# A change to a kernel

A Trainium2 kernel in Tile. Each change is traced through the code before it is run; then its result is given, and at the end why.

## The inputs

From the reference program:

~~~python
D_MODEL = 1024
BATCH = 1
SEQ = 256
DEPTH = 1
MEM_LEN = 256
DA_HEADS = 4
DA_HEAD_DIM = 64
DA_V_DIM = 2 * DA_HEAD_DIM
DA_QK_WIDTH = DA_HEADS * 2 * DA_HEAD_DIM
DA_WIDTH = DA_HEADS * DA_V_DIM
RW_HEADS = 4
RW_HEAD_DIM = 64
RW_WIDTH = RW_HEADS * RW_HEAD_DIM
RW_DECAY_LORA = 64
RW_AAA_LORA = 64
RW_GATE_LORA = 128
RW_COLS = 3 * RW_WIDTH + RW_DECAY_LORA + RW_AAA_LORA + RW_GATE_LORA
MEM_HEADS = 4
MEM_HEAD_DIM = 64
MEM_WIDTH = MEM_HEADS * MEM_HEAD_DIM
D_MIX = DA_WIDTH + RW_WIDTH + MEM_WIDTH
D_IN = 2 * DA_QK_WIDTH + DA_WIDTH + RW_COLS + MEM_WIDTH
Q_BLOCK = 128
N_GROUPS = 4
EXPERTS_PER_GROUP = 4
N_EXPERTS = N_GROUPS * EXPERTS_PER_GROUP
TOP_K_IN_GROUP = 2
D_EXPERT = 512
RMS_EPS = 1e-6
RW_GN_EPS = 64e-5
MASK_VALUE = -1e30
DEPTH_2 = 2
HEAD_DIM = 64
N_HEADS = D_MODEL // HEAD_DIM
A_HEADS = N_HEADS // 2
A_BRANCHES = ((128, 1), (512, 4), (2048, 16))
B_HEADS = N_HEADS - A_HEADS
B_Q_RANK = D_MODEL // 4
IDX_HEADS = 8
IDX_DIM = 32
TOPK_MAX = 256
def setup_inputs(seed=0):
    out = dict(first_inputs(seed))
    for name, value in second_inputs(seed + 1).items():
        if name != "x":
            out[name + "_2"] = value
    return out
def setup_inputs(seed=0):
    import zlib
    import numpy as np
    out = dict(_drawn_inputs(seed))
    spreads = {}
    factors = {'da_lambda_q2': 2.722,
     'da_lambda_k2': 22.514,
     'rw_w2': 22.561,
     'rw_k_k': 23.313,
     'rw_k_a': 3.92,
     'rw_gn_w': 18.435,
     'rw_gn_b': 29.231,
     'mem_norm': 7.357,
     'mem_q_norm': 7.652,
     'mem_k_norm': 8.0,
     'b_group_router': 15.965,
     'b_expert_router': 30.75,
     'final_g_2': 23.823,
     'hyb_cq_g_2': 49.007,
     'swa_sinks_2': 11.321,
     'da_q_norm': 8.0,
     'da_k_norm': 5.717,
     'da_lambda_q1': 46.376,
     'da_lambda_k1': 64.0,
     'da_subln': 6.274,
     'ffn_norm': 6.031,
     'norm_g_2': 2.695,
     'rel_bias_table_2': 3.867}
    for name, (base, spread) in spreads.items():
        noise = np.random.default_rng([zlib.crc32(name.encode()), seed]).standard_normal(out[name].shape)
        drawn = base * np.exp(spread * noise) if base else spread * noise
        out[name] = jnp.asarray(drawn.astype(out[name].dtype))
    for name, factor in factors.items():
        out[name] = (out[name] * factor).astype(out[name].dtype)
    return out
~~~

## The kernel

This version passes the check below. Parts that the changes do not touch are left out, as marked.

~~~python
import itertools
import math
from contextlib import ExitStack, contextmanager
import numpy as np
import concourse.bacc as _bacc
import concourse.bass as bass
import concourse.tile as _tile
from concourse import mybir
from concourse.bass_utils import run_bass_kernel_spmd as _run
F32 = mybir.dt.float32
F32R = mybir.dt.float32r
BF16 = mybir.dt.bfloat16
I32 = mybir.dt.int32
U32 = mybir.dt.uint32
AF = mybir.ActivationFunctionType
OP = mybir.AluOpType
AX = mybir.AxisListType
PSUM = bass.MemoryType.PSUM
DRAM = bass.MemoryType.DRAM
T = 256
D = 1024
# ... lines 22 to 24 left out
class Net:
    def __init__(self, ctx, tc, I):
        self.ctx, self.tc, self.nc, self.I = ctx, tc, tc.nc, I
        nc = self.nc
        self.const = ctx.enter_context(tc.tile_pool(name="const", bufs=1))
        self.wk = ctx.enter_context(tc.tile_pool(name="wk", bufs=2))
        self.dram = ctx.enter_context(tc.tile_pool(name="dram", bufs=1, space=DRAM))
        self.raw0 = ctx.enter_context(tc.tile_pool(name="raw0", bufs=RAW))
        self.ahead, self.lo = [], nc.vector
        self.n = 0
        self.setup()
    def nm(self, s):
        self.n += 1
        return f"{s}_{self.n}"
# ... lines 39 to 45 left out
    def acc(self):
        return self.bank("acc")
    def trp(self):
        return self.bank("tr")
# ... lines 50 to 53 left out
        self.ident = self.const.tile([128, 128], F32, name="ident")
        nc.gpsimd.memset(self.ident, 1.0)
        nc.gpsimd.affine_select(self.ident, self.ident, pattern=[[-1, 128]], compare_op=OP.is_equal,
                                fill=0.0, base=0, channel_multiplier=1)
# ... lines 58 to 61 left out
    def col(self, name, i=0, n=1):
        o = COLS[name][0]
        return self.cols[:, o + i:o + i + n]
    def load(self, src, pieces=1):
        if self.ahead:
            return self.ahead.pop(0)
        r = next(self.ring).tile([128, 4096], F32, name=self.nm("raw"), tag="raw")
# ... lines 69 to 80 left out
    def mm3(self, out, a, b, start, stop):
        mm = self.nc.tensor.matmul
        mm(out, a[0], b[0], start=start, stop=False)
        mm(out, a[0], b[1], start=False, stop=False)
        mm(out, a[1], b[0], start=False, stop=stop)
    def rstd(self, ss, eps, out=None):
        r = self.wk.tile([128, ss.shape[-1]], F32, name=self.nm("rstd"), tag="rstd", bufs=8) if out is None else out
        self.nc.gpsimd.tensor_scalar(r, ss, eps, None, OP.add)
        self.nc.gpsimd.tensor_tensor(r, r, self.mhalf.to_broadcast(list(r.shape)), OP.pow)
        return r
    def prep(self, h, gain, into=None):
        nc = self.nc
        xh, xl = into or (self.wk.tile([128, 8, T], F32R, name=self.nm(n), tag=n, bufs=1) for n in ("xh", "xl"))
        for t in range(2):
            for a in range(2):
                ps = self.trp()
                for i in range(4):
                    k = a * 4 + i
                    nc.tensor.transpose(ps[:, i * 128:(i + 1) * 128], h[t][:, k * 128:(k + 1) * 128], self.ident)
                p3 = ps.rearrange("p (k t) -> p k t", k=4)
                xf = self.wk.tile([128, 4, 128], F32, name=self.nm("xf"), tag="xf")
                g = self.col(gain, a * 4, 4)
                nc.vector.tensor_tensor(xf, p3, g.unsqueeze(2).to_broadcast([128, 4, 128]), OP.mult)
                dh = xh[:, a * 4:a * 4 + 4, t * 128:(t + 1) * 128]
                dl = xl[:, a * 4:a * 4 + 4, t * 128:(t + 1) * 128]
                nc.scalar.copy(dh, xf)
                (nc.vector if a else nc.gpsimd).tensor_tensor(dl, xf, dh.bitcast(F32), OP.subtract)
        rs = []
        for t in range(2):
            sq = self.wk.tile([128, D], BF16, name=self.nm("sq"), tag="sq", bufs=1)
            ss = self.wk.tile([128, 1], F32, name=self.nm("ss"), tag="ss", bufs=4)
            nc.scalar.activation(sq, h[t], AF.Square, scale=1.0 / 32, accum_out=ss)
            rs.append(self.rstd(ss, 1e-6))
        return xh, xl, rs
# ... lines 115 to 134 left out
    def weights(self, extra, nsplit):
        with ExitStack() as st:
            pools = [self.raw0] * RAW
            if extra:
                pools += [st.enter_context(self.tc.tile_pool(name=self.nm("raw"), bufs=extra))] * extra
            if nsplit:
                self.wsp = st.enter_context(self.tc.tile_pool(name=self.nm("wsp"), bufs=nsplit))
            self.ring = itertools.cycle(pools)
            yield
# ... lines 144 to 150 left out
    def ffn(self, h, idx):
        nc = self.nc
        xh, xl, rs = self.prep(h, f"ffn_g{idx}")
# ... lines 154 to 156 left out
        for j in range(6):
# ... lines 158 to 167 left out
            for t in range(2):
# ... lines 169 to 175 left out
                p3 = ps[:, :n].rearrange("p (k t) -> p k t", t=128)
# ... lines 177 to 179 left out
        src = [wsrc[11 + b][:, :(4 if b < 5 else 2) * 1024] for b in range(6)]
        return self.project_back(src, hh, hl, h, range(22), TAILS[idx], scale=0.5)
# ... lines 182 to 185 left out
        ps = self.trp()
# ... lines 187 to 191 left out
    def load_bias(self, h0):
        b = self.ph.tile([128, 4, T], F32, name=self.nm("bias"), tag="bias", bufs=2)
        v = self.bvec
        src = bass.AP(v.tensor, v.offset + h0 * BL, [[1, 128], [BL, 4], [1, T]])
        self.nc.scalar.dma_start(b, src)
        return b
    def row_bc(self, cols):
        nc = self.nc
        ps = self.trp()
        for t in range(2):
            nc.tensor.transpose(ps[:, t * 128:(t + 1) * 128], cols[t].to_broadcast([128, 128]), self.ident)
        bc = self.wk.tile([128, T], F32, name=self.nm("bc"), tag="bc", bufs=2)
# ... lines 204 to 207 left out
        ps = [self.split(w[:, k * n:min(k + kk, nk) * n]) for k in range(0, nk, kk)]
# ... lines 209 to 218 left out
    def projT(self, get, xh, xl, nk=8, c0=0):
        ps = self.acc()
# ... lines 221 to 223 left out
    def projN(self, get, c0, n, xh, xl, first=False):
# ... lines 225 to 230 left out
    def attn_scores(self, qT, kT, biases, sink=None, raw=False):
        nc, wk = self.nc, self.ph
        out, dens = [], []
        for e in range(2):
# ... lines 235 to 239 left out
            nm = wk.tile([128, 2], F32, name=self.nm("nm"), tag="nm", bufs=4)
            den = wk.tile([128, 2], F32, name=self.nm("den"), tag="den", bufs=4)
            for b, sl in ((0, slice(0, 128)), (1, slice(128, 384))):
                nc.vector.tensor_tensor_reduce(s[:, sl], ps[:, sl], biases[e][b], -1.0, 3.0e38, OP.add, OP.min,
                                               nm[:, b:b + 1])
                nc.scalar.activation(s[:, sl], s[:, sl], AF.Exp, bias=nm[:, b:b + 1], scale=-1.0,
                                     accum_out=den[:, b:b + 1])
            if sink is not None:
                es = wk.tile([128, 2], F32, name=self.nm("es"), tag="es", bufs=4)
# ... lines 249 to 257 left out
    def attn_out(self, s2, v, vcol, oh, ol, j):
        nc, wk = self.nc, self.ph
        po = self.acc()
        for e in range(2):
            r = slice(64 * e, 64 * e + 64)
            pt = self.trp()
# ... lines 264 to 279 left out
    def project_back(self, wsrc, xh, xl, h, order, tail, scale=None, tags=("acc",) * 4):
# ... lines 281 to 284 left out
        for b, src in enumerate(wsrc):
# ... lines 286 to 316 left out
    def swa(self, h):
        nc = self.nc
        W = self.I["swa"]
        xh, xl, rs = self.prep(h, "swa_g")
        bc = self.row_bc(rs)
# ... lines 322 to 345 left out
    def hyb(self, h):
        nc, wk = self.nc, self.ph
        W = self.I["hyb"]
# ... lines 349 to 352 left out
        xh, xl, rs = self.prep(h, "hyb_g")
        bc = self.row_bc(rs)
# ... lines 355 to 360 left out
        for t in range(2):
            sq = self.wk.tile([128, D], BF16, name=self.nm("sq"), tag="sq", bufs=1)
            ss = self.wk.tile([128, 1], F32, name=self.nm("ss"), tag="ss", bufs=4)
# ... lines 364 to 370 left out
            p3 = ps[:, :256].rearrange("p (k t) -> p k t", k=2)
            xf = self.wk.tile([128, 4, 128], F32, name=self.nm("xf"), tag="xf")
# ... lines 373 to 392 left out
        for hd in range(8):
# ... lines 394 to 400 left out
            rl = wk.tile([128, 384], F32, name=self.nm("rl"), tag="sc", bufs=4)
# ... lines 402 to 408 left out
        for b, sl, _ in blocks:
# ... lines 410 to 445 left out
    def mixers(self, x):
        nc, wk = self.nc, self.ph
        c1 = wk.tile([128, NC1], F32, name="c1", tag="c1", bufs=1)
        self.c1 = c1
        self.cm = self.const.tile([128, NCM], F32, name="cm")
        xh, xl, rs = self.prep(x, "attn_g")
        bc = self.row_bc(rs)
        W = self.I["win"]
        nc.scalar.dma_start(self.cm, self.I["colsm"])
        rw = self.rwkv_inputs(W, xh, xl, bc)
# ... lines 456 to 502 left out
        for t in range(2):
# ... lines 504 to 507 left out
            p3 = ps[:, :256].rearrange("p (j t) -> p j t", j=2)
            nc.scalar.copy(oh[:, 4:6, ts], p3)
            nc.vector.tensor_sub(ol[:, 4:6, ts], p3, oh[:, 4:6, ts].bitcast(F32))
        W = self.I["wout"]
# ... lines 512 to 515 left out
    def sb(self, shape, tag, bufs=1, cls="a"):
        n = int(np.prod(shape))
        for size, count in CLASSES[cls]:
# ... lines 519 to 544 left out
    def rwkv(self, rw):
        nc = self.nc
        sb = lambda shape, tag, bufs=1: self.sb(shape, tag, cls="r")
        mm, tr = nc.tensor.matmul, nc.tensor.transpose
# ... lines 549 to 560 left out
        for src, bank, rows in ((zp, zp, slice(0, 64)), (ap, ap, slice(64, 128))):
            for hp in range(2):
                mm(bank[:, hp * T:hp * T + T], wa2[rows, hp * 128:hp * 128 + 128], xwa[rows], start=True, stop=True)
        kk, sq = sb([2, T], "kk"), sb([2, T], "kksq")
# ... lines 565 to 602 left out
        for hp in range(2):
            S, A, K = sg[:, hp, :], a[:, hp, :], kk[:, hp, :]
# ... lines 605 to 614 left out
        tiles = lambda z: [z[:, 0, :], z[:, 1, :]]
# ... lines 616 to 623 left out
        N0T, X, XT, N2, N2T, N4 = (sb([8, 64], z) for z in ("N0T", "X", "XT", "N2", "N2T", "N4"))
        hs = [slice(0, 4), slice(4, 8)]
        of = [(par, hp, e, slice(64 * par, 64 * par + 64), slice(64 * e, 64 * e + 64))
              for hp in range(2) for e in range(2) for par in range(2)]
        ck = lambda t, par: slice((2 * t + par) * 64, (2 * t + par) * 64 + 64)
        def against_kr(t, src, dst, banks):
            p3 = [b.rearrange("p (i t) -> p i t", i=4) for b in banks]
# ... lines 631 to 640 left out
        def chunks(t, bank, lhsT, rhs):
            p3 = bank.rearrange("p (i c) -> p i c", c=64)
# ... lines 643 to 651 left out
        for t in range(2):
            s = hs[t]
            p3 = [b[:, :256].rearrange("p (i c) -> p i c", c=64) for b in banks]
# ... lines 655 to 683 left out
        for name, src, dst in (("off16", v, Vn), ("off32", None, KC), ("off64", nbT, NBn)):
            QT = sb([8, 64], "QT")
            G = sb([8, 64], "G")
# ... lines 687 to 711 left out
        for t in range(2):
            p3 = self.rkb().rearrange("p (i c) -> p i c", c=128)
# ... lines 714 to 737 left out
        for c in (1, 2):
            ps = self.rkb()
            nxt = sb([2, 64], "S")
            for e in range(2):
                es = slice(64 * e, 64 * e + 64)
# ... lines 743 to 770 left out
        act.activation(xg, xg, AF.Tanh, scale=0.5)
# ... lines 772 to 775 left out
        g, gw, gc = sb([8, 64], "g"), sb([8, 64], "gw"), sb([8, 64], "gc")
# ... lines 777 to 786 left out
        py, pe = self.rkb(), [self.rkb(), self.rkb()]
        for t in range(2):
            s = hs[t]
            p3 = py[:, t * 256:t * 256 + 256].rearrange("p (i c) -> p i c", c=64)
# ... lines 791 to 816 left out
    def head_norm(self, x, nh, out, eps=1e-6):
        nc = self.nc
        sq = self.sb([512], "hsq", 1)
        n = nh * 64
        nc.scalar.activation(sq[:, :n], x, AF.Square, scale=0.125)
        ss = self.sb([8], "hss", 2)
# ... lines 823 to 838 left out
    def diff_consts(self):
        nc, sb = self.nc, self.sb
        pos = sb([2 + T], "pos").bitcast(I32)
# ... lines 842 to 856 left out
        nc.vector.tensor_tensor(nlam, ls[:, 1:2], ls[:, 0:1], OP.subtract)
        nc.vector.tensor_scalar(nlam, nlam, -(0.8 - 0.6 * math.exp(0.0)), None, OP.add)
        return dist, nlam
    def diff_attn(self, qT, kT, v, dist, nlam, oh, ol):
        nc, sb = self.nc, self.sb
        parts = ((0, slice(0, 128)), (1, slice(128, 384)))
        po = [None, None]
# ... lines 864 to 874 left out
        def second(h, s):
            pt = self.trp()
            for i in range(3):
                nc.tensor.transpose(pt[:, i * 128:(i + 1) * 128], s[:, i * 128:(i + 1) * 128], self.ident)
            pT = sb([384], "pT", 2)
            nc.scalar.copy(pT, pt[:, :384])
            hs = slice(128 * h, 128 * h + 128)
            if h == 0:
                po[:] = [self.acc(), self.acc()]
            nc.tensor.matmul(po[0][:, hs], pT[:, 0:128], v[0][:, hs], start=True, stop=True)
            nc.tensor.matmul(po[1][:, hs], pT[:, 128:256], v[0][:, hs], start=True, stop=False)
            nc.tensor.matmul(po[1][:, hs], pT[:, 256:384], v[1][:, hs], start=False, stop=True)
        self.staggered(4, first, second)
        for t in range(2):
            o = sb([512], "do", 1)
            nc.scalar.copy(o, po[t])
            sq = sb([512], "hsq", 1)
            nc.scalar.activation(sq, o, AF.Square, scale=128.0 ** -0.5)
            ss = sb([8], "hss", 2)
            v4 = lambda z: z.rearrange("p (h c) -> p h c", h=4)
            nc.vector.tensor_reduce(ss[:, :4], v4(sq), AX.X, OP.add)
            self.rstd(ss[:, :4], 1e-6, out=ss[:, :4])
            nc.vector.tensor_tensor(v4(o), v4(o), ss[:, :4].unsqueeze(2).to_broadcast([128, 4, 128]), OP.mult)
            ps = self.trp()
            for h in range(4):
                nc.tensor.transpose(ps[:, h * 128:h * 128 + 128], o[:, h * 128:h * 128 + 128], self.ident)
            xf = self.wk.tile([128, 4, 128], F32, name=self.nm("xf"), tag="xf")
            nc.vector.tensor_scalar(xf, ps.rearrange("p (h t) -> p h t", h=4), self.k1("subln"),
                                    1.0 - (0.8 - 0.6 * math.exp(0.0)), OP.mult, OP.mult)
            ts = slice(t * 128, t * 128 + 128)
            nc.scalar.copy(oh[:, 0:4, ts], xf)
            nc.vector.tensor_sub(ol[:, 0:4, ts], xf, oh[:, 0:4, ts].bitcast(F32))
    def mem_attn(self, qT, kT, mkv, oh, ol):
        nc, sb = self.nc, self.sb
        def first(j):
            out = []
            for e in range(2):
                r = slice(64 * e, 64 * e + 64)
                ps = self.acc()
                s = sb([512], "ms", 4)
                nm, den = sb([2], "nm", 4), sb([2], "den", 4)
                for t in range(2):
                    sl = slice(t * 256, t * 256 + 256)
                    nc.tensor.matmul(ps[:, sl], qT[r, j, t * 128:t * 128 + 128], kT[r, j, :], start=True, stop=True)
                nc.vector.tensor_reduce(nm, ps.rearrange("p (t k) -> p t k", t=2), AX.X, OP.max, negate=True)
                for t in range(2):
                    sl = slice(t * 256, t * 256 + 256)
                    nc.scalar.activation(s[:, sl], ps[:, sl], AF.Exp, bias=nm[:, t:t + 1], accum_out=den[:, t:t + 1])
                nc.vector.reciprocal(den, den)
                for t in range(2):
                    sl = slice(t * 256, t * 256 + 256)
                    nc.vector.tensor_scalar(s[:, sl], s[:, sl], den[:, t:t + 1], None, OP.mult)
                out.append(s)
            return out
        def second(j, s2):
            po = self.acc()
            for e in range(2):
                r = slice(64 * e, 64 * e + 64)
                pt = self.trp()
                for kb in range(2):
                    for t in range(2):
                        nc.tensor.transpose(pt[:, kb * 256 + t * 128:kb * 256 + t * 128 + 128],
                                            s2[e][:, t * 256 + kb * 128:t * 256 + kb * 128 + 128], self.ident)
                pT = sb([512], "mpT", 2)
                nc.scalar.copy(pT, pt)
                c = 256 + 128 * j + 64 * e
                for kb in range(2):
                    nc.tensor.matmul(po[r, :T], mkv[kb][:, c:c + 64], pT[:, kb * 256:kb * 256 + 256],
                                     start=kb == 0, stop=kb == 1)
            nc.scalar.copy(oh[:, 6 + j, :], po[:, :T])
            nc.vector.tensor_sub(ol[:, 6 + j, :], po[:, :T], oh[:, 6 + j, :].bitcast(F32))
# ... lines 946 to 1077 stand in the diff
                for i in range(2):
                    k = 2 * b + i
# ... lines 1080 to 1109 stand in the diff
        def second(p, kept):
            hT, PT, gate = kept
            po = [self.trp(), self.trp()]
            for b in range(2):
                w = self.load(W[6 * p + 4 + b])
                for i in range(2):
                    k = 2 * b + i
                    for a in range(2):
                        for e in range(2):
                            o = (2 * e + i) * 1024 + a * 512
# ... lines 1120 to 1129 stand in the diff
                ys.append((yh, yl))
            for t in range(2):
                for a in range(2):
                    for n in range(2):
# ... lines 1134 to 1164 stand in the diff
                        for b in range(6):
                            wj = p.tile([128, 2048], F32, name=f"ow{e}{b}", tag=f"ow{b}")
                            src = self.I["moe"][bass.ds(pair * 6 + b, 1)].rearrange("a p n -> (a p) n")
                            nc.gpsimd.dma_start(wj, src[:, e * 2048:e * 2048 + 2048])
                            w.append(wj)
                        gate = p.tile([128, 2, 1], F32, name=f"og{e}", tag="og")
                        nc.vector.tensor_copy(gate, self.over[:, :, bass.ds(pair * 2 + e, 1)])
                        for t in range(2):
                            ps = [self.acc(), self.acc()]
# ... lines 1174 to 1182 stand in the diff
                            nc.vector.tensor_tensor(hd, ps[1], s, OP.mult)
                            pt = self.trp()
                            for k in range(4):
                                nc.tensor.transpose(pt[:, k * 128:k * 128 + 128], hd[:, k * 128:k * 128 + 128],
                                                    self.ident)
# ... lines 1188 to 1194 stand in the diff
                                       stop=k == 3)
                                s = slice(a * 512, a * 512 + 512)
                                nc.vector.scalar_tensor_tensor(h[t][:, s], po, gate[:, t, :], h[t][:, s],
                                                               OP.mult, OP.add)
    def final(self, h, fg, out):
        nc = self.nc
        for t in range(2):
            o = self.ph.tile([128, D], F32, name=self.nm("fo"), tag="fo", bufs=1)
            ss = self.wk.tile([128, 2], F32, name=self.nm("fs"), tag="fs", bufs=2)
            sum_ = self.wk.tile([128, 1], F32, name=self.nm("ss"), tag="ss", bufs=4)
            halves = [slice(0, 512), slice(512, 1024)]
            for a, s in enumerate(halves):
                nc.scalar.activation(o[:, s], h[t][:, s], AF.Square, scale=1.0 / 32, accum_out=ss[:, a:a + 1])
            nc.vector.tensor_add(sum_, ss[:, 0:1], ss[:, 1:2])
            r = self.rstd(sum_, 1e-6)
            for a, s in enumerate(halves):
                nc.vector.scalar_tensor_tensor(o[:, s], h[t][:, s], r, fg[:, s], OP.mult, OP.mult)
                (nc.scalar if a else nc.sync).dma_start(out[t * 128:(t + 1) * 128, s], o[:, s])
    def run(self, out):
        nc = self.nc
        h = self.new_h()
        for t in range(2):
            nc.sync.dma_start(h[t], self.I["x"][t * 128:(t + 1) * 128])
# ... lines 1218 to 1227 stand in the diff
                h = self.ffn(h, 0)
            with self.phase():
                h = self.hyb(h)
            for i in (1, 2):
                with self.phase():
                    h = self.ffn(h, i)
            with self.phase():
                h = self.swa(h)
            with self.phase():
                fg = self.ph.tile([128, D], F32, name="fg", bufs=1)
                nc.scalar.dma_start(fg, self.I["final_g"])
# ... lines 1239 to 1250 stand in the diff
NCOL = 0
CLASSES = {"r": ((8, 8), (128, 2), (260, 4), (512, 14), (1024, 5)),
           "a": ((8, 12), (128, 1), (260, 2), (384, 3), (512, 9), (1024, 2))}
BL = 384
def _add(name, n):
    global NCOL
# ... lines 1257 to 1262 left out
for _n in ("attn_g", "mem_g", "moe_g"):
    _add(_n, 8)
# ... lines 1265 to 1268 left out
for _n, _w in (("mu", 8), ("wa0k", 6), ("kk_g", 2), ("rk_g", 2), ("daq_g", 1), ("dak_g", 1), ("subln", 1),
# ... lines 1270 to 1272 left out
    COLS1[_n] = (NC1, _w)
    NC1 += _w
def _blk(w, c0, n):
    k = w.shape[0] // 128
    return w[:, c0:c0 + n].reshape(k, 128, n).transpose(1, 0, 2).reshape(128, k * n)
def _cols(*ws):
    return np.concatenate([_blk(w, c, 128) for w in ws for c in range(0, w.shape[1], 128)], 1)
def pack_ffn(w1, w3, w2):
    out = []
    for j in range(5):
        out.append(_blk(w1, 512 * j, 512))
        out.append(_blk(w3, 512 * j, 512))
    out.append(np.concatenate([_blk(w1, 2560, 256), _blk(w3, 2560, 256)], 1))
    for b in range(5):
        out.append(_blk(w2[512 * b:512 * b + 512], 0, 1024))
    last = _blk(w2[2560:], 0, 1024)
    out.append(np.concatenate([last, np.zeros_like(last)], 1))
    return np.ascontiguousarray(np.stack(out))
def bias_const():
    d = np.arange(BL) - 127
    df = np.maximum(d, 1).astype(np.float32)
    big = 16 + (np.log(df / np.float32(16)) / np.float32(math.log(128.0)) * np.float32(16)).astype(np.int32)
    bucket = np.where(d < 16, np.maximum(d, 0), np.minimum(big, 31))
    onehot = (bucket[None, :] == np.arange(32)[:, None]).astype(np.float32)
    c = (d <= 128).astype(np.int32) + (d % 4 == 0) + (d % 16 == 0)
    ok = d >= 0
    rows = np.empty((32, BL), np.float32)
    rows[:8] = np.where(ok & (c > 0), np.log(np.maximum(c, 1).astype(np.float32)), -1e30)
# ... lines 1301 to 1303 left out
def colvec(v):
    return np.asarray(v).reshape(-1, 128).T
def cols1(X):
    c = np.zeros((128, NC1), np.float32)
    def put(name, arr):
# ... lines 1309 to 1312 left out
        assert arr.shape == (128, n), (name, arr.shape)
# ... lines 1314 to 1328 left out
    p = np.arange(128)[:, None]
    m = np.arange(64)[None]
    q = p % 64
    one = lambda z: z.astype(np.float32)
    put("bsel", one(p // 64 == np.arange(2)[None]))
# ... lines 1334 to 1339 left out
    put("reset", one(np.arange(260) % 65 == 0))
    return c
def pack(X):
    X = {k: np.asarray(v) for k, v in X.items()}
    A = {}
    c = np.zeros((128, NCOL), np.float32)
    def put(name, arr):
        o, n = COLS[name]
        assert arr.shape[1] == n, (name, arr.shape)
        c[:arr.shape[0], o:o + n] = arr
    for i in range(4):
        l, s = divmod(i, 2)
# ... lines 1352 to 1354 left out
    A["bconst"] = np.concatenate([*bias_const(), tab, tab], 1).astype(np.float32)
# ... lines 1356 to 1359 left out
    A["swa"] = np.stack([_cols(b0), _cols(w[:, :512]), _cols(w[:, 512:1024]),
# ... lines 1361 to 1366 left out
    A["hyb"] = np.stack([_blk(va, 0, 512),
# ... lines 1368 to 1376 left out
    put("moe_g", colvec(X["ffn_norm"][0]))
    A["cols1"] = cols1(X)
    w = X["w_in"][0]
    rw = [w[:, 1536 + 128 * i:1664 + 128 * i] for i in RW_ORDER]
    A["win"] = np.stack([_cols(*rw[:4]), _cols(*rw[4:])] + [_blk(w, c, 512) for c in (0, 512, 1024)])
# ... lines 1382 to 1384 left out
    A["wout"] = np.stack([_blk(wo[:512], 0, 1024), _blk(wo[512:], 0, 1024)])
    ps = X["positions"][0]
    lam = np.concatenate([X[f"da_lambda_{n}"][0] for n in ("q1", "k1", "q2", "k2")])
    A["lam"] = np.tile(lam[None], (128, 1))
    A["pos"] = np.concatenate([ps.reshape(2, 128).T, np.tile(ps[None], (128, 1))], 1).astype(np.int32)
    m = np.zeros((128, NCM), np.float32)
# ... lines 1391 to 1400 stand in the diff
    blocks = []
    for p in range(8):
        gu = [np.concatenate([X["w_e_gate"][0, e], X["w_e_up"][0, e]], 1) for e in (2 * p, 2 * p + 1)]
        dn = [X["w_e_down"][0, e] for e in (2 * p, 2 * p + 1)]
        for ws in (gu, dn):
            blocks += [np.concatenate([_blk(w[c:c + 256], 0, 1024) for w in ws], 1)
                       for c in range(0, ws[0].shape[0], 256)]
    A["moe"] = np.stack(blocks)
# ... lines 1409 to 1413 left out
def kernel(**inputs):
    arrays = {k: np.ascontiguousarray(v) for k, v in pack(inputs).items()}
    nc = _bacc.Bacc("TRN2", target_bir_lowering=False, num_devices=1)
    I = {k: nc.dram_tensor(f"in_{k}", list(v.shape), mybir.dt.from_np(v.dtype), kind="ExternalInput").ap()
         for k, v in arrays.items()}
    out = nc.dram_tensor("out", [T, D], F32, kind="ExternalOutput").ap()
# ... lines 1420 to 1422 left out
    return r.results[0]["out"].reshape(1, T, D)
~~~

## The check

Each version is built for the chip and then run in the instruction-level simulator with its race detector on. The run must end, and the outputs must be finite and agree with the reference within bounds. A version can fail by a data race, a semaphore race, a deadlock, NaN or inf, wrong values, a read of memory that it has not written, or a refusal by the build. The simulator fills memory that was never written with NaN and refuses most reads of bytes that still belong to an earlier tile. Tile gives a tile its slot at its first write; tiles of one tag take their slots in the order in which the code first writes them, while other ready work may be reordered; a deadlock over slots is found when the kernel is built.

## Change 1, to the kernel above

~~~diff
--- before.py
+++ after.py
@@ -946,132 +946,125 @@
         self.staggered(2, first, second)
     def moe(self, h):
         nc, wk = self.nc, self.ph
-        mm, tr = nc.tensor.matmul, nc.tensor.transpose
+        mm, tr, tt = nc.tensor.matmul, nc.tensor.transpose, nc.vector.tensor_tensor
         cm = self.cm
         ck = lambda n: cm[:, COLSM[n][0]:COLSM[n][0] + COLSM[n][1]]
-        st = lambda shape, tag: wk.tile([128] + shape, F32, name=self.nm(tag), tag=tag, bufs=1)
-        rh, rl = (wk.tile([128, 512], F32R, name=n, tag="yr", bufs=4)[:, :160].rearrange("p (k n) -> p k n", k=8)
-                  for n in ("rh", "rl"))
-        rw = ck("router").rearrange("p (k n) -> p k n", k=8)
-        nc.scalar.copy(rh, rw)
-        nc.gpsimd.tensor_tensor(rl, rw, rh.bitcast(F32), OP.subtract)
-        xh, xl, rs = self.prep(h, "moe_g")
-        L = st([2, 20], "L")
+        st = lambda shape, tag, dt=F32: wk.tile([128] + shape, dt, name=self.nm(tag), tag=tag, bufs=1)
+        bc = lambda z, *s: z.to_broadcast([128] + list(s))
+        rg = st([8, 20], "rg")
+        nc.gpsimd.tensor_tensor(rg, ck("router").rearrange("p (k n) -> p k n", k=8),
+                                bc(self.col("moe_g", 0, 8).unsqueeze(2), 8, 20), OP.mult)
+        count = st([256], "count", BF16)
+        nc.gpsimd.tensor_copy(count, cm[:, COLSM["tri"][0]:COLSM["tri"][0] + 256])
+        tri, ones = count[:, 0:128], count[:, 128:256]
+        hT = self.wk.tile([128, 8, T], F32, name="hT", tag="xh", bufs=1)
+        L, rs = st([2, 20], "L"), []
+        for t in range(2):
+            for a in range(2):
+                ps = self.trp()
+                for i in range(4):
+                    k = 4 * a + i
+                    tr(ps[:, i * 128:i * 128 + 128], h[t][:, k * 128:k * 128 + 128], self.ident)
+                nc.vector.tensor_copy(hT[:, 4 * a:4 * a + 4, t * 128:t * 128 + 128],
+                                      ps.rearrange("p (k t) -> p k t", k=4))
+            sq = self.wk.tile([128, D], BF16, name=self.nm("sq"), tag="sq", bufs=1)
+            ss = self.wk.tile([128, 1], F32, name=self.nm("ss"), tag="ss", bufs=4)
+            nc.scalar.activation(sq, h[t], AF.Square, scale=1.0 / 32, accum_out=ss)
+            rs.append(self.rstd(ss, 1e-6))
+        ps = [self.acc(), self.acc()]
+        for t in range(2):
+            for k in range(8):
+                mm(ps[t][:, :20], hT[:, k, t * 128:t * 128 + 128], rg[:, k, :], start=k == 0, stop=k == 7)
+            nc.vector.scalar_tensor_tensor(L[:, t, :], ps[t][:, :20], rs[t], ck("rbias"), OP.mult, OP.add)
+        self.moe_rs = rs
+        L4 = L.rearrange("p t (s e) -> p (t s) e", e=4)
+        C, rank = st([10, 4, 2, 4], "C"), st([2, 5, 4], "rank")
+        for i, op in enumerate((OP.is_ge, OP.is_gt)):
+            tt(C[:, :, :, i, :], bc(L4.unsqueeze(2), 10, 4, 4), bc(L4.unsqueeze(3), 10, 4, 4), op)
+        C32 = C.rearrange("p s e i f -> p s (e i f)")
+        tt(C32, C32, bc(ck("ahead").unsqueeze(1), 10, 32), OP.mult)
+        nc.vector.tensor_reduce(rank.rearrange("p t s e -> p (t s e)"), C.rearrange("p s e i f -> p (s e) (i f)"),
+                                AX.X, OP.add)
+        og, Mk = st([2, 4], "og"), st([2, 16], "Mk", BF16)
+        nc.vector.tensor_scalar(og, rank[:, :, 0, :], 0.0, None, OP.is_equal)
+        ogb = bc(og.unsqueeze(3), 2, 4, 4)
+        g4 = lambda z: z.rearrange("p t (g e) -> p t g e", g=4)
+        nc.vector.scalar_tensor_tensor(g4(Mk), rank[:, :, 1:5, :], 2.0, ogb, OP.is_lt, OP.mult)
         ps = self.trp()
-        for k in range(8):
-            self.mm3(ps[:20, :T], (rh[:, k, :], rl[:, k, :]), (xh[:, k, :], xl[:, k, :]), k == 0, k == 7)
-        lt = wk.tile([128, 512], F32, name="lt", tag="es", bufs=1)[:, :T]
-        nc.scalar.copy(lt[:20], ps[:20, :T])
-        ps = self.trp()
-        for t in range(2):
-            tr(ps[:, t * 32:t * 32 + 20], lt[:20, t * 128:(t + 1) * 128], self.ident[:20, :20])
-            nc.vector.scalar_tensor_tensor(L[:, t, :], ps[:, t * 32:t * 32 + 20], rs[t], ck("rbias"), OP.mult, OP.add)
-        nh = [wk.tile([128, D], F32R, name=self.nm("nh"), tag="nh", bufs=2) for _ in range(2)]
-        nl = [wk.tile([128, D], F32R, name=self.nm("nl"), tag="nl", bufs=2) for _ in range(2)]
-        self.moe_rows = (nh, nl)
-        for t in range(2):
+        mm(ps[:, 0:16], tri, Mk[:, 0], start=True, stop=True)
+        mm(ps[:, 16:32], ones, Mk[:, 0], start=True, stop=False)
+        mm(ps[:, 16:32], tri, Mk[:, 1], start=False, stop=True)
+        pos = st([2, 16], "pos")
+        tt(pos, ps[:, 0:32].rearrange("p (t e) -> p t e", t=2), Mk, OP.mult)
+        iota = ck("iota").unsqueeze(1).unsqueeze(1)
+        def places(p):
+            P = wk.tile([128, 2, 128], F32, name=self.nm("P"), tag="P", bufs=2)
+            Pr = wk.tile([128, 2, 128], F32, name=self.nm("Pr"), tag="Pr", bufs=1)
+            tt(P.rearrange("p t (e s) -> p t e s", e=2), bc(pos[:, :, 2 * p:2 * p + 2].unsqueeze(3), 2, 2, 64),
+               bc(iota, 2, 2, 64), OP.is_equal)
+            for t in range(2):
+                nc.vector.tensor_scalar(Pr[:, t, :], P[:, t, :], rs[t], None, OP.mult)
+            return P, Pr
+        def gather(p, Pr):
+            xe = self.wk.tile([128, 2, 8, 128], F32, name=self.nm("xe"), tag="xl", bufs=1)[:, p % 2]
             for a in range(2):
-                s = slice(a * 512, a * 512 + 512)
-                xn = wk.tile([128, 512], F32, name=self.nm("xn"), tag="yf", bufs=2)
-                nc.scalar.activation(xn, h[t][:, s], AF.Copy, scale=rs[t])
-                nc.scalar.copy(nh[t][:, s], xn)
-                nc.gpsimd.tensor_tensor(nl[t][:, s], xn, nh[t][:, s].bitcast(F32), OP.subtract)
-        tt, red = nc.vector.tensor_tensor, nc.vector.tensor_reduce
-        bc = lambda z, *s: z.to_broadcast([128] + list(s))
-        key = ck("key4").unsqueeze(1)
-        def first_max(x, tag):
-            m, eq, km = st([2, 1], tag + "m"), st([2, 4], tag + "e"), st([2, 1], tag + "k")
-            red(m, x, AX.X, OP.max)
-            tt(eq, x, bc(m, 2, 4), OP.is_equal)
-            tt(eq, eq, bc(key, 2, 4), OP.mult)
-            red(km, eq, AX.X, OP.max)
-            o = st([2, 4], tag + "o")
-            tt(o, bc(key, 2, 4), bc(km, 2, 4), OP.is_equal)
-            return o, m
-        gl = L[:, :, 0:4]
-        og, gm = first_max(gl, "g")
-        ge, gs = st([2, 4], "ge"), st([2, 1], "gs")
-        tt(ge, gl, bc(gm, 2, 4), OP.subtract)
-        nc.scalar.activation(ge, ge, AF.Exp)
-        red(gs, ge, AX.X, OP.add)
-        nc.vector.reciprocal(gs, gs)
-        el4, el = st([2, 4, 4], "el4"), st([2, 4], "el")
-        tt(el4, L[:, :, 4:20].rearrange("p t (g e) -> p t g e", g=4), bc(og.unsqueeze(3), 2, 4, 4), OP.mult)
-        red(el, el4.rearrange("p t g e -> p t e g"), AX.X, OP.add)
-        o1, v1 = first_max(el, "a")
-        el2 = st([2, 4], "el2")
-        nc.vector.scalar_tensor_tensor(el2, o1, -3.0e38, el, OP.mult, OP.add)
-        o2, v2 = first_max(el2, "b")
-        gm4 = st([2, 4], "gm4")
-        tt(gm4, o1, o2, OP.add)
-        G, Mk = st([2, 4, 4], "G"), st([2, 4, 4], "Mk")
-        ogb = bc(og.unsqueeze(3), 2, 4, 4)
-        tt(Mk, bc(gm4.unsqueeze(2), 2, 4, 4), ogb, OP.mult)
-        M2, G2 = Mk.rearrange("p t g e -> p t (g e)"), G.rearrange("p t g e -> p t (g e)")
-        ps = self.trp()
-        mm(ps[:, 0:16], ck("tri"), M2[:, 0], start=True, stop=True)
-        mm(ps[:, 16:32], ck("ones"), M2[:, 0], start=True, stop=False)
-        mm(ps[:, 16:32], ck("tri"), M2[:, 1], start=False, stop=True)
-        pos = st([2, 16], "pos")
-        p3 = ps[:, 0:32].rearrange("p (t e) -> p t e", t=2)
-        nc.vector.scalar_tensor_tensor(pos, p3, 1.0, M2, OP.add, OP.mult)
-        nc.vector.tensor_scalar(pos, pos, -1.0, None, OP.add)
-        iota = ck("iota").unsqueeze(1)
-        def places(q):
-            P = wk.tile([128, 2, 256], F32R, name=self.nm("P"), tag="P", bufs=2)
-            for t in range(2):
-                tt(P[:, t, :].rearrange("p (e s) -> p e s", e=4), bc(pos[:, t, 4 * q:4 * q + 4].unsqueeze(2), 4, 64),
-                   bc(iota, 4, 64), OP.is_equal)
-            return P
-        def gather(q, P):
-            xe = self.wk.tile([128, 8, 256], F32, name=self.nm("xe"), tag="xh" if q % 2 == 0 else "xl", bufs=1)
-            for k in range(0, 8, 2):
                 ps = self.trp()
-                for i in range(2):
+                for i in range(4):
+                    k = 4 * a + i
                     for t in range(2):
-                        for n, src in enumerate((nh, nl)):
-                            mm(ps[:, i * 256:i * 256 + 256], src[t][:, (k + i) * 128:(k + i) * 128 + 128], P[:, t, :],
-                               start=t == 0 and n == 0, stop=t == 1 and n == 1)
-                if k % 4:
-                    for i in range(2):
-                        nc.scalar.activation(xe[:, k + i, :], ps[:, i * 256:i * 256 + 256], AF.Copy,
-                                             scale=self.col("moe_g", k + i))
-                else:
-                    nc.vector.tensor_tensor(xe[:, k:k + 2, :], ps.rearrange("p (k s) -> p k s", k=2),
-                                            bc(self.col("moe_g", k, 2).unsqueeze(2), 2, 256), OP.mult)
+                        mm(ps[:, i * 128:i * 128 + 128], h[t][:, k * 128:k * 128 + 128], Pr[:, t, :], start=t == 0,
+                           stop=t == 1)
+                for i in range(0, 4, 2):
+                    k = 4 * a + i
+                    p3 = ps[:, i * 128:i * 128 + 256].rearrange("p (k s) -> p k s", k=2)
+                    if i:
+                        for j in range(2):
+                            nc.scalar.activation(xe[:, k + j, :], p3[:, j, :], AF.Copy, scale=self.col("moe_g", k + j))
+                    else:
+                        tt(xe[:, k:k + 2, :], p3, bc(self.col("moe_g", k, 2).unsqueeze(2), 2, 128), OP.mult)
             return xe
         Ps, xes = {0: places(0)}, {}
-        xes[0] = gather(0, Ps[0])
-        ex, w1 = st([2, 1], "ex"), st([2, 1], "w1")
-        tt(ex, v2, v1, OP.subtract)
-        nc.scalar.activation(ex, ex, AF.Exp)
-        nc.vector.tensor_scalar(w1, ex, 1.0, None, OP.add)
+        xes[0] = gather(0, Ps[0][1])
+        el4, el, o12, gx = st([2, 4, 4], "el4"), st([2, 2], "el"), st([2, 2, 4, 4], "o12"), st([2, 4], "gx")
+        for i in range(2):
+            o = o12[:, i]
+            nc.vector.scalar_tensor_tensor(o, rank[:, :, 1:5, :], float(i), ogb, OP.is_equal, OP.mult)
+            tt(el4, g4(L[:, :, 4:20]), o, OP.mult)
+            nc.vector.tensor_reduce(el[:, :, i:i + 1], el4.rearrange("p t g e -> p t (g e)"), AX.X, OP.add)
+        gl, gs, w1, w2 = L[:, :, 0:4], st([2, 1], "gs"), st([2, 1], "w1"), st([2, 1], "w2")
+        nc.vector.tensor_reduce(gs, gl, AX.X, OP.max)
+        tt(gx, gl, bc(gs, 2, 4), OP.subtract)
+        nc.scalar.activation(gx, gx, AF.Exp)
+        nc.vector.tensor_reduce(gs, gx, AX.X, OP.add)
+        nc.vector.reciprocal(gs, gs)
+        tt(w2, el[:, :, 1:2], el[:, :, 0:1], OP.subtract)
+        nc.scalar.activation(w2, w2, AF.Exp)
+        nc.vector.tensor_scalar(w1, w2, 1.0, None, OP.add)
         nc.vector.reciprocal(w1, w1)
         tt(w1, w1, gs, OP.mult)
-        tt(ex, ex, w1, OP.mult)
-        gw = st([2, 4], "gw")
-        tt(gw, o1, bc(w1, 2, 4), OP.mult)
-        tt(o2, o2, bc(ex, 2, 4), OP.mult)
-        tt(gw, gw, o2, OP.add)
-        tt(G, bc(gw.unsqueeze(2), 2, 4, 4), ogb, OP.mult)
-        over = wk.tile([128, 2, 16], F32, name="over", tag="over", bufs=1)
-        nc.vector.scalar_tensor_tensor(over, pos, float(SLOTS), G2, OP.is_ge, OP.mult)
-        big = st([2], "big")
-        nc.vector.tensor_reduce(big[:, 0:1], pos.rearrange("p t e -> p (t e)"), AX.X, OP.max)
+        tt(w2, w2, w1, OP.mult)
+        G2, G = st([2, 16], "G"), st([2, 16], "Gb")
+        f2 = lambda i: o12[:, i].rearrange("p t g e -> p t (g e)")
+        tt(G2, f2(0), bc(w1, 2, 16), OP.mult)
+        tt(G, f2(1), bc(w2, 2, 16), OP.mult)
+        tt(G2, G2, G, OP.add)
+        over = st([2, 16], "over")
+        nc.vector.scalar_tensor_tensor(over, pos, float(SLOTS), G2, OP.is_gt, OP.mult)
+        big = st([1], "big")
+        nc.vector.tensor_reduce(big, pos.rearrange("p t e -> p (t e)"), AX.X, OP.max)
         tb = self.trp()
-        tr(tb[:1, :128], big[:, 0:1], self.ident)
-        flag = wk.tile([1, 2], I32, name="flag", tag="flag", bufs=1)
-        fm = st([2], "fm")
-        nc.vector.tensor_reduce(fm[:1, 0:1], tb[:1, :128], AX.X, OP.max)
-        nc.vector.tensor_copy(flag[:1, 0:1], fm[:1, 0:1])
+        tr(tb[:1, :128], big, self.ident)
+        flag = wk.tile([1, 1], I32, name="flag", tag="flag", bufs=1)
+        fm = st([1], "fm")
+        nc.vector.tensor_reduce(fm[:1], tb[:1, :128], AX.X, OP.max)
+        nc.vector.tensor_copy(flag, fm[:1])
         self.flag, self.over = flag, over
         W = self.I["moe"]
         y = [[self.acc(), self.acc()] for _ in range(2)]
         def first(p):
-            q, j = divmod(p, 2)
-            if j == 0 and q < 3:
-                Ps[q + 1] = places(q + 1)
-            xe, P = xes[q], Ps[q]
+            if p < 7:
+                Ps[p + 1] = places(p + 1)
+            xe, P = xes[p], Ps[p][0]
             ps = [self.acc(), self.acc()]
             for b in range(4):
                 w = self.load(W[6 * p + b])
@@ -1080,30 +1073,27 @@
                     for c in range(2):
                         for e in range(2):
                             o = (2 * e + i) * 1024 + c * 512
-                            s = j * 128 + e * 64
-                            mm(ps[c][e * 64:e * 64 + 64, :], xe[:, k, s:s + 64], w[:, o:o + 512], start=k == 0,
-                               stop=k == 7)
-            if j == 0 and q < 3:
-                xes[q + 1] = gather(q + 1, Ps[q + 1])
-            js = slice(j * 128, j * 128 + 128)
+                            mm(ps[c][e * 64:e * 64 + 64, :], xe[:, k, e * 64:e * 64 + 64], w[:, o:o + 512],
+                               start=k == 0, stop=k == 7)
+            if p < 7:
+                xes[p + 1] = gather(p + 1, Ps[p + 1][1])
             pt = self.trp()
             for t in range(2):
-                tr(pt[:, t * 128:t * 128 + 128], P[:, t, js].bitcast(F32), self.ident)
+                tr(pt[:, t * 128:t * 128 + 128], P[:, t, :], self.ident)
             for t in range(2):
-                mm(pt[:, T:T + 2], P[:, t, js].bitcast(F32), G2[:, t, 2 * p:2 * p + 2], start=t == 0, stop=t == 1)
-            PT = wk.tile([128, T], F32R, name=self.nm("PT"), tag="PT", bufs=2)
+                mm(pt[:, T:T + 2], P[:, t, :], G2[:, t, 2 * p:2 * p + 2], start=t == 0, stop=t == 1)
+            PT = self.wk.tile([128, T], F32R, name=self.nm("PT"), tag="bc", bufs=2)
             nc.scalar.copy(PT, pt[:, :T])
             gate = wk.tile([128, 1], F32, name=self.nm("gate"), tag="gate", bufs=2)
             for e in range(2):
                 r = slice(64 * e, 64 * e + 64)
                 nc.vector.tensor_copy(gate[r], pt[r, T + e:T + e + 1])
-            s = wk.tile([128, 512], F32, name=self.nm("es"), tag="es", bufs=1)
+            s = self.wk.tile([128, 512], F32, name=self.nm("es"), tag="sq", bufs=1)
             nc.scalar.activation(s, ps[0], AF.Silu)
-            hd = wk.tile([128, 512], F32, name=self.nm("eh"), tag="eh", bufs=1)
-            tt(hd, ps[1], s, OP.mult)
+            tt(s, ps[1], s, OP.mult)
             pt = self.trp()
             for i in range(4):
-                tr(pt[:, i * 128:i * 128 + 128], hd[:, i * 128:i * 128 + 128], self.ident)
+                tr(pt[:, i * 128:i * 128 + 128], s[:, i * 128:i * 128 + 128], self.ident)
             hT = wk.tile([128, 512], F32, name=self.nm("eT"), tag="eT", bufs=2)
             nc.scalar.copy(hT, pt)
             return hT, PT, gate
@@ -1120,10 +1110,10 @@
                             mm(po[a][e * 64:e * 64 + 64, :], hT[:, k * 128 + e * 64:k * 128 + e * 64 + 64],
                                w[:, o:o + 512], start=k == 0, stop=k == 3)
             ys = []
+            yr = self.wk.tile([128, 4, 512], F32R, name=self.nm("yr"), tag="xh", bufs=1)
             for a in range(2):
-                yf = wk.tile([128, 512], F32, name=self.nm("yf"), tag="yf", bufs=2)
-                yh = wk.tile([128, 512], F32R, name=self.nm("yh"), tag="yr", bufs=4)
-                yl = wk.tile([128, 512], F32R, name=self.nm("yl"), tag="yr", bufs=4)
+                yf = self.wk.tile([128, 512], F32, name=self.nm("yf"), tag="xf")
+                yh, yl = yr[:, 2 * a], yr[:, 2 * a + 1]
                 nc.vector.tensor_scalar(yf, po[a], gate, None, OP.mult)
                 nc.scalar.copy(yh, yf)
                 nc.vector.tensor_sub(yl, yf, yh.bitcast(F32))
@@ -1134,31 +1124,32 @@
                         mm(y[t][a], PT[:, t * 128:t * 128 + 128], ys[a][n], start=p == 0 and n == 0,
                            stop=p == 7 and n == 1)
         self.staggered(8, first, second)
+        return y
+    def add(self, h, y):
         for t in range(2):
             for a in range(2):
                 s = slice(a * 512, (a + 1) * 512)
-                tt(h[t][:, s], y[t][a], h[t][:, s], OP.add)
-        return h
+                self.nc.vector.tensor_add(h[t][:, s], y[t][a], h[t][:, s])
     def moe_overflow(self, h):
         nc, tc = self.nc, self.tc
-        nh, nl = self.moe_rows
+        rs = self.moe_rs
         mm = nc.tensor.matmul
-        n = nc.values_load(self.flag[0:1, 0:1], min_val=-1, max_val=255)
-        with tc.If(n >= SLOTS):
+        n = nc.values_load(self.flag[0:1, 0:1], min_val=0, max_val=256)
+        with tc.If(n > SLOTS):
             with tc.tile_pool(name="over", bufs=1) as p:
-                xT = p.tile([128, 2, 2, D], F32, name="oxT")
-                for n, src in enumerate((nh, nl)):
-                    for t in range(2):
-                        for a in range(2):
-                            ps = self.trp()
-                            for i in range(4):
-                                nc.tensor.transpose(ps[:, i * 128:i * 128 + 128],
-                                                    src[t][:, (4 * a + i) * 128:(4 * a + i) * 128 + 128].bitcast(F32),
-                                                    self.ident)
-                            nc.vector.tensor_tensor(
-                                xT[:, n, t, a * 512:a * 512 + 512].rearrange("p (k t) -> p k t", k=4),
-                                ps.rearrange("p (k t) -> p k t", k=4),
-                                self.col("moe_g", 4 * a, 4).unsqueeze(2).to_broadcast([128, 4, 128]), OP.mult)
+                xT = p.tile([128, 2, D], F32, name="oxT")
+                for t in range(2):
+                    hn = p.tile([128, D], F32, name=f"ohn{t}", tag="ohn")
+                    nc.vector.tensor_scalar(hn, h[t], rs[t], None, OP.mult)
+                    for a in range(2):
+                        ps = self.trp()
+                        for i in range(4):
+                            k = 4 * a + i
+                            nc.tensor.transpose(ps[:, i * 128:i * 128 + 128], hn[:, k * 128:k * 128 + 128], self.ident)
+                        nc.vector.tensor_tensor(
+                            xT[:, t, a * 512:a * 512 + 512].rearrange("p (k t) -> p k t", k=4),
+                            ps.rearrange("p (k t) -> p k t", k=4),
+                            self.col("moe_g", 4 * a, 4).unsqueeze(2).to_broadcast([128, 4, 128]), OP.mult)
                 with tc.For_i(0, 8) as pair:
                     for e in range(2):
                         w = []
@@ -1174,9 +1165,8 @@
                             for c in range(2):
                                 for k in range(8):
                                     o = (k % 2) * 1024 + c * 512
-                                    for n in range(2):
-                                        mm(ps[c], xT[:, n, t, k * 128:k * 128 + 128], w[k // 2][:, o:o + 512],
-                                           start=k == 0 and n == 0, stop=k == 7 and n == 1)
+                                    mm(ps[c], xT[:, t, k * 128:k * 128 + 128], w[k // 2][:, o:o + 512],
+                                       start=k == 0, stop=k == 7)
                             s = p.tile([128, 512], F32, name=f"os{e}{t}", tag="os")
                             hd = p.tile([128, 512], F32, name=f"oh{e}{t}", tag="oh")
                             nc.scalar.activation(s, ps[0], AF.Silu)
@@ -1188,7 +1178,7 @@
                             hT = p.tile([128, 512], F32, name=f"oT{e}{t}", tag="oT")
                             nc.vector.tensor_copy(hT, pt)
                             for a in range(2):
-                                po = self.acc()
+                                po = self.trp()
                                 for k in range(4):
                                     o = (k % 2) * 1024 + a * 512
                                     mm(po, hT[:, k * 128:k * 128 + 128], w[4 + k // 2][:, o:o + 512], start=k == 0,
@@ -1218,10 +1208,11 @@
         with self.banks(**BANKS1), self.weights(0, 3), self.phase():
             h = self.mixers(h)
         with self.banks(acc=6, tr=2), self.phase():
-            with self.weights(5, 0):
-                h = self.moe(h)
+            with self.weights(MOE_RAW, 0):
+                y = self.moe(h)
             ahead = [self.load(self.I["ffn0"][0])]
             self.moe_overflow(h)
+            self.add(h, y)
         self.ahead = ahead
         with self.banks(acc=6, tr=2), self.weights(1, 5):
             with self.phase():
@@ -1239,12 +1230,13 @@
                 h = self.ffn(h, 3)
                 self.final(h, fg, out)
 SLOTS = 64
+MOE_RAW = 5
 PLAN = "EPqCQkKmnvMNDoda"
 TAILS = {0: 2, 1: 2, 2: 2, 3: 5, "swa": 2, "hyb": 2, "mix": 4}
 RW_ORDER = (6, 2, 3, 0, 1, 4, 5, 7)
 COLSM = {}
 NCM = 0
-for _n, _w in (("router", 160), ("rbias", 20), ("key4", 4), ("iota", 64), ("tri", 128), ("ones", 128)):
+for _n, _w in (("router", 160), ("rbias", 20), ("ahead", 32), ("iota", 64), ("tri", 128), ("ones", 128)):
     COLSM[_n] = (NCM, _w)
     NCM += _w
 COLS = {}
@@ -1391,10 +1383,12 @@
     rw = np.concatenate([X["w_group_router"][0], X["w_expert_router"][0]], 1)
     rb = np.concatenate([X["b_group_router"][0], X["b_expert_router"][0]])
     p = np.arange(128)
+    e = np.arange(4)
+    ahead = np.stack([e[None] < e[:, None], e[None] > e[:, None]], 1).astype(np.float32)
     for name, arr in (("router", _blk(rw, 0, 20)), ("rbias", np.tile(rb[None], (128, 1))),
-                      ("key4", np.tile(np.float32([[4, 3, 2, 1]]), (128, 1))),
-                      ("iota", np.tile(np.arange(64, dtype=np.float32)[None], (128, 1))),
-                      ("tri", (p[:, None] < p[None]).astype(np.float32)), ("ones", np.ones((128, 128), np.float32))):
+                      ("ahead", np.tile(ahead.reshape(1, 32), (128, 1))),
+                      ("iota", np.tile(np.arange(1, 65, dtype=np.float32)[None], (128, 1))),
+                      ("tri", (p[:, None] <= p[None]).astype(np.float32)), ("ones", np.ones((128, 128), np.float32))):
         o, n = COLSM[name]
         m[:, o:o + n] = arr
     A["colsm"] = m
~~~

### Trace

1. Hunks in order.
- `moe` router: `prep` replaced by fp32 `hT` (self.wk "xh"), `rg`, bf16 `count`, two `acc` banks for logits; ranks through `C`, `rank`; `pos` 1-based.
- `places`/`gather`: per pair; `P` bufs=2, `Pr` bufs=1, `xe` half of one "xl" tile, bufs=1.
- Gates, `over`, `flag`: rewritten.
- `first`: index by p; `PT` on "bc", `s` on "sq".
- `second`: `yr` on "xh", `yf` on "xf"; `moe` returns `y`; new `add`.
- `moe_overflow`: `hn` from `h`; `po` from `trp`.
- `run`: `add` after the overflow; `MOE_RAW`; constants `ahead`, `iota`, `tri`.

2. Does `xe` fit one slot? The line is `xe = self.wk.tile([128, 2, 8, 128], F32, name=self.nm("xe"), tag="xl", bufs=1)[:, p % 2]`. Every `gather` call makes a new tile under a tag with one slot. The half index changes the offset only; the tile takes the whole 8 KiB slot. A tile is released after all its accessors. So tile p+1 gets its slot only after all readers of tile p finish.

3. Order of the trips for `xe`. `gather(0)` runs before the loop and writes tile 0, half 0. In `first(0)`: `places(1)`, then 32 matmuls read `xe[:, k, e * 64:e * 64 + 64]` of tile 0, then `xes[1] = gather(1, ...)`. The PE part of gather(1) writes `trp` banks; the evacuations into tile 1 wait for tile 0's readers, which stand earlier on PE. Those readers need only `w` and two `acc` banks. Trip 3: first(3) reads tile 3, half 1, then writes tile 4, half 0. Trip 7: no gather. Each tile is read only in the half `p % 2` it wrote, k = 0..7: a = 0, 1; i = 0 writes k, k+1 on DVE, i = 2 writes k+2, k+3 on ACT. All eight k are written. Readers precede the next writer in program order, so no cycle arises.

4. `Pr` and `P`. `Pr(p)` is read by gather(p) only. `places(p+1)` comes at the head of first(p), after gather(p) in first(p-1). One slot suffices. `P(p)` is read at the end of first(p); `P(p+1)` is written at its head: two live, bufs=2. `P(p+2)` waits for readers in first(p), earlier code. Both counts hold.

5. Tags shared in self.wk. "xh": `hT` [8, 256] fp32 is 8192 B, last read by the logits matmuls; `yr` [4, 512] is 8192 B, written in second(p), read by that trip's `y` matmuls. "sq": [128, 1024] bf16 is 2048 B, `s` 512 fp32 is 2048 B. "xf": 4×128×4 = 2048 B, `yf` the same, pool default bufs=2. "bc": `PT(p)` lives from first(p) to second(p), bufs=2 as before; `staggered` is left out. The local `hT` in `first` is a separate name and tag "eT". No tag grows, and `nh`, `nl` (16 KiB) go away.

6. PSUM slots. `acc=6`: the two logit banks end with `L`. Then `y` holds 4 and `ps` 2. With `add` moved, `y` stays live across `tc.If`. Inside, `ps = [self.acc(), self.acc()]` takes the 2 free banks; `po` moved to `trp`. In `trp` (2): `pt` is read by `tensor_copy(hT, pt)` before `po`; each `po` is read by the `scalar_tensor_tensor` that follows. Peak acc demand is 4 + 2 = 6. `bank` is left out. In `first`, gather takes two `trp` tiles and `second` holds two, each freed by reads that depend only on earlier code.

7. Does anything disturb the bits of `y`? The Trainium skill, PSUM page, states that a starting matmul clears written-bits over its bank and the quadrants it writes, leaving data. In gather, `ps[:, i*128:...]` groups run t = 0, 1 to completion before the next i starts. In `pt`, the two transposes finish before the two-matmul group at `T:T+2`. `y` owns its banks. No two open groups share a bank and quadrant.

8. Ranks. `C[p,s,e,i,f]`: in0 is `unsqueeze(2)`, value L4[s,f]; in1 is L4[s,e]. `ahead[e,0,f] = f<e`, `ahead[e,1,f] = f>e`, flattened (e i f), matching `C32`. So rank(e) counts f<e with L[f] ≥ L[e] and f>e with L[f] > L[e]: a permutation with ties to the lowest index. s = 0 is the group logits, 1..4 the expert groups. `og` is rank 0; `Mk` is rank < 2 times `og`. Each operand of the two compares into `C` is written with three free dims. `(t s)` merges since 20 = 5×4. `(e i f)`, `(s e)`, `(i f)` are contiguous.

9. Positions. `COLSM` puts "tri" then "ones" adjacent, so `count` of 256 columns covers both; 0 and 1 are exact in bf16. Both matmul operands are bf16, the output fp32. With `p <= m`, the count is inclusive: first token 1, last up to 256. `pos = count × Mk` is 0 for unselected tokens, and `iota` 1..64 never matches 0. Overflow: `pos > 64`, `n > SLOTS`, range 0..256. Position 64 maps to slot 63; 65 overflows. All four constants agree.

10. Gates. `o12` has shape [128, 2, 2, 4, 4]; `o12[:, i]` is (t g e), `ogb` matches. `el[:, t, i]` is the logit of rank i. w1 = gs / (1 + exp(v2 − v1)), w2 = exp(v2 − v1) × w1, as before. `gs` is rewritten after `gx` reads it; Tile orders it. `G2` is complete before `over` and `first`. exp of a non-positive value stays finite.

11. Gather values. out[d, s] = Σ h[tok, d] × rs[tok] × onehot, then times `moe_g`. One nonzero term per slot, empty slots give 0. Plain fp32 matmuls are already used for the experts. Logits: (h × g) W equals h (g × W); `rg[p,k,n]` scales by `moe_g` column k, the layout `_blk` gives. Only rounding differs; a routing flip needs a near-tie. The bounds are not printed.

12. Engine legality. `rg` and `count` run on GpSimd with SBUF operands only. `tt(s, ps[1], s)`, `tt(pos, ps...)`, `tensor_add(h, y, h)` take one PSUM input each, the limit the Trainium skill's PSUM page gives. `PT` is F32R, written by a ScalarE copy; `yh`, `yl` slices of F32R `yr` are written by ACT and DVE. `P` is now fp32 on both sides of its matmul.

13. Overflow reads. `hn = h[t] × rs[t]` needs the pre-expert `h`; `add` now follows, so `h` is unchanged, and both `xT` halves are built before the loop's in-place updates. `rs` holds two of eight "rstd" slots; no further `rstd` is made before the `If`. The pool "over" shrinks: `xT` 16 KiB becomes 8 KiB plus `hn` 4 KiB. `run` keeps `h`, updated in place by `add`.

14. Weighing. No fault followed from the printed lines. The riskiest new access is the single-slot `xe` write, closed by `xes[p + 1] = gather(...)` standing after the `mm(ps[c]...)` readers. Next is `y` live across the `If`, closed by `po = self.trp()`. The residual risk lies in a builder check or slot scheduling in unprinted helpers. The version is expected to pass.

Verdict before the run: it passes the check (chance of passing: 70 in 100).

### Result

The version deadlocked.

~~~text
DeadlockException: Deadlock detected!
Tile raw_703_3855 (needed by I-3856, InstDMACopy from kernel.py::71) is waiting for a slot of tag 'raw' of pool 'raw0' (bufs=3); all of that tag's slots are held by raw_618_3307, raw_675_3697, raw_692_3787.
Tile acc_623_3382 (needed by I-3323, BassTileConditionalBlock from kernel.py::1138) is waiting for a slot of tag 'acc' of pool 'pp_385' (bufs=6); only 4 of that tag's slots are held (by acc_427_2284, acc_428_2285, acc_429_2286, acc_430_2287), but this control-flow block can't start until as many are free as its body uses.
If the tiles on a line above must be live at the same time, raise bufs= for their tag or give some of them another tag.
  line 1414, in kernel: with _tile.TileContext(nc, schedule_with_timeline_sim=True) as tc, ExitStack() as ctx:
~~~

## Trying a fix

The second message line names the fault: `acc_623_3382`, needed by the conditional block I-3323, waits while `acc_427_2284` to `acc_430_2287` hold four of six slots. Those are the four `y` banks, kept because `self.add(h, y)` now follows `self.moe_overflow(h)`. The block reserves its slots before starting, and `ps = [self.acc(), self.acc()]` under `e` and `t` creates eight tiles. Step 6 counted two live tiles; the message shows two free slots do not suffice. `y` cannot go first: `hn` needs the earlier `h`. The first line, `raw_703_3855` behind three held `raw0` slots, likely follows, since later loads await work on `h`. A repair must cap the body at two `acc` tiles: one pair per `pair` trip, reused. `po` already uses `trp`, whose slots nobody outside keeps.

~~~diff
--- before.py
+++ after.py
@@ -1152,4 +1152,5 @@
                             self.col("moe_g", 4 * a, 4).unsqueeze(2).to_broadcast([128, 4, 128]), OP.mult)
                 with tc.For_i(0, 8) as pair:
+                    ps = [self.acc(), self.acc()]
                     for e in range(2):
                         w = []
@@ -1162,5 +1163,4 @@
                         nc.vector.tensor_copy(gate, self.over[:, :, bass.ds(pair * 2 + e, 1)])
                         for t in range(2):
-                            ps = [self.acc(), self.acc()]
                             for c in range(2):
                                 for k in range(8):
~~~

The body then names two `acc` tiles, and 4 + 2 = 6 matches the pool. Each trip's `start` matmul rewrites a bank after the `Silu` and the `hd` product of the previous trip have read it, and Tile orders those accesses. No tile or byte is added. The remaining risk is a second fault behind the deadlock, such as a rounding bound or a routing near-tie, since the version never ran. Chance of passing: 82 in 100.

The patched version passed the check.

The run confirms that the block starts with the `acc` pair made once per `pair` trip; it was the simulator, not a chip. The result does not say whether the inputs took the `tc.If` branch. The patch cures the fault and keeps the change. Capping the body at two `acc` tiles was one repair, not one that had to be: copying `y` out to SBUF before the block would free its slots as well, if there is room for the copy. That `acc_427_2284` to `acc_430_2287` are `y` follows from the code: the four numbers are consecutive, as `y = [[self.acc(), self.acc()] for _ in range(2)]` makes them, and no other `acc` tile of `moe` is read after the block.

## Why change 1 failed

The deciding rule comes from the message: a control-flow block cannot start until as many slots of a tag are free as its body uses. What the body uses is settled before any of it runs, so a peak counted tile by tile does not answer it; the number asked for is not printed, but it was more than the two slots left free. The wait closes into a cycle because the only readers of `y` stand in `add`, which comes after the block and needs the block's in-place updates of `h`.

In the passing kernel the body made even more `acc` tiles, since `po` was one too, but the add into `h` closed `moe` and freed `y` before `tc.If`.

On a chip. The build stops while the instructions are being ordered, so no program exists and nothing reaches a chip.

The trace in hindsight. Step 6 reached the place and closed it wrongly: "Inside, `ps = [self.acc(), self.acc()]` takes the 2 free banks" and "Peak acc demand is 4 + 2 = 6". It counted tiles live at one moment, as in straight-line code, and assumed without checking that a conditional block takes slots one tile at a time. The question of what the block reserves on entry was never asked. Step 14 then named `po = self.trp()` as the closing line; it takes `po` off the `acc` tag but leaves the `ps` tiles, and the patched version moved those out of the `e` and `t` loops. Step 14 was also wrong that no fault followed from the printed lines: the `ps` line and the new place of `add` are both printed.

To carry over. When a change keeps pool tiles live across a control-flow block such as `tc.If` and their readers come after it, count the tiles of that tag first written inside the body, static loops unrolled, against the slots left free. If the body first writes no more than that, the tag does not hold the block back; if it first writes more, the block may be unable to start, even where fewer are live at once. More tiles than slots is not a fault by itself, since a body can reuse slots: the patched body creates sixteen `trp` tiles on two slots, and the passing kernel's body sixteen `acc` tiles on six. The peak number live at once does not settle whether the block can start.
